# A change to a kernel

A Trainium2 kernel in raw Bass. Each change is traced through the code before it is run; then its result is given, and at the end why.

## The inputs

From the reference program:

~~~python
D_MODEL = 1024
BATCH = 1
SEQ = 512
DEPTH = 2
N_MIXERS = 2
N_LRU_LAYERS = (DEPTH + 1) // 2
N_FOX_LAYERS = DEPTH // 2
EPS = 1e-6
LRU_WIDTH = 1536
LRU_BLOCKS = 12
LRU_BLOCK_W = LRU_WIDTH // LRU_BLOCKS
CONV_WIDTH = 4
LRU_C = 8.0
FOX_HEADS = 16
FOX_HEAD_DIM = 64
FOX_WIDTH = FOX_HEADS * FOX_HEAD_DIM
Q_BLOCK = 128
NEG_INF = -1e30
D_CONV = D_MODEL
CONV_WIDTH_2 = 3
RET_HEADS = 4
RET_QK_DIM = 128
RET_V_DIM = 256
RET_QK = RET_HEADS * RET_QK_DIM
RET_V = RET_HEADS * RET_V_DIM
CHUNK = 128
ROPE_BASE = 10000.0
D_FF = 4 * D_MODEL
MAX_START = 1024
IN_SIZES = (D_CONV, D_CONV, D_CONV, RET_QK, RET_QK, RET_V, RET_V, D_MODEL, D_MODEL)
D_IN = 3 * D_CONV + 2 * RET_QK + 2 * RET_V + 2 * D_MODEL
_drawn_inputs = setup_inputs
def setup_inputs(seed=0):
    out = dict(first_inputs(seed))
    for name, value in second_inputs(seed + 1).items():
        if name != "x":
            out[name + "_2"] = value
    return out
def setup_inputs(seed=0):
    import zlib
    import numpy as np
    out = dict(_drawn_inputs(seed))
    spreads = {}
    factors = {'lru_ba': 8.0,
     'lru_bx': 8.0,
     'ret_norm_2': 7.135,
     'norm_final_2': 8.05,
     'norm_mlp_2': 3.457}
    for name, (base, spread) in spreads.items():
        noise = np.random.default_rng([zlib.crc32(name.encode()), seed]).standard_normal(out[name].shape)
        drawn = base * np.exp(spread * noise) if base else spread * noise
        out[name] = __import__('jax').numpy.asarray(drawn.astype(out[name].dtype))
    for name, factor in factors.items():
        out[name] = (out[name] * factor).astype(out[name].dtype)
    return out
~~~

## The kernel

This version passes the check below. Parts that the changes do not touch are left out, as marked.

~~~python
import math
from contextlib import ExitStack
import numpy as np
import concourse.bass as bass
from concourse import mybir
from concourse.alu_op_type import AluOpType as ALU
F32 = mybir.dt.float32
F32R = mybir.dt.float32r
BF16 = mybir.dt.bfloat16
I32 = mybir.dt.int32
ACT = mybir.ActivationFunctionType
AX_X = mybir.AxisListType.X
P = 128
SEQ = 512
D = 1024
DT = D // P
TT = SEQ // P
EPS = 1e-6
LRU_W = 1536
LT = LRU_W // P
LRU_C = 8.0
CONV1 = 4
HEADS = 16
HD = 64
# ... lines 25 to 31 left out
CB, CC, CU, CQ, CK, CV, CG, CGA, CGB = (int(v) for v in np.cumsum(
    [0, D, D, D, RH * RQK, RH * RQK, RH * RV, RH * RV, D]))
KT = 2
CW = KT * 512
RING = 4
# ... lines 37 to 39 left out
V_NG = 0
# ... lines 41 to 67 left out
class Step:
    def __init__(self, kind, chunks=0, turns=0, incs=None, **args):
        self.kind, self.chunks, self.turns, self.args = kind, chunks, turns, args
        self.incs = incs or {}
class Loop:
    def __init__(self, name, count, body):
        self.name, self.count, self.body = name, count, body
SPLIT = {"a_hi": 4, "a_lo": 4}
# ... lines 76 to 83 stand in the diff
    "forget": {"act_out": 1, "vec": 22},
# ... lines 85 to 91 stand in the diff
    "ret_out": {"act_out": 1, "vec": TT + 7},
    "ret_turn": SPLIT,
    "g": {"act_out": 4},
    "gb": {"act_out": 4},
# ... lines 96 to 98 left out
    "cb": {"vec": 16, **SPLIT},
    "ga": {"act_out": 4},
    "merge": {"vec": 4, **SPLIT},
    "up": {"vec": 4, **SPLIT},
    "final": {"act_out": 1, "vec": 1},
}
STATS = {"stats": 1, "sumsq_read": 1, "vec": 1 + TT}
def schedule():
    def s(kind, chunks=0, turns=0, stats=False, **args):
        incs = dict(INCS[kind])
        if stats:
            for k, v in STATS.items():
                incs[k] = incs.get(k, 0) + v
# ... lines 112 to 131 stand in the diff
                              s("ret_out", 0, 1, hh=0), s("ret_out", 0, 1, hh=1),
                              s("g", 4, 1), s("ret_turn", 0, 1)]),
             Loop("half", 2, [s("gb", 4, 1), s("ret_proj", 4, 1)]),
             Loop("half", 2, [s("cc", 4, 1), s("cu", 4, 1), s("cb", 4, 1), s("ga", 4, 1)]),
             s("merge", 4, 1, j=0), s("merge", 4, 1, j=1), *last_product(4, "m", "mlp"),
             Loop("quarter", 4, [s("up", 4, 1, True, j=0), s("up", 4, 1, j=1),
                                 s("residual", 4, 1, k="y", j=0), s("residual", 4, 1, k="y", j=1)]),
             *norm("next")]
    return lru + fox + [Loop("layer", LAYERS, layer), s("final")]
COUNTED = ("turn", "chunk", "used", "a_hi", "a_lo", "act_out", "vec", "stats", "sumsq_read", "halves")
# ... lines 142 to 148 stand in the diff
    if isinstance(item, Step):
        return step_delta(item)
    total = {k: 0 for k in COUNTED}
# ... lines 152 to 155 left out
class Tally:
    def __init__(self):
        self.fixed = {k: 0 for k in COUNTED}
        self.loops = []
        self.mark = {}
        self.fresh_stats = False
    def value(self, name, plus=0, times=1):
        out = times * self.fixed[name] + plus
        for _, var, per in self.loops:
            if per[name]:
                out = var * (times * per[name]) + out
        return out
# ... lines 168 to 186 left out
def build(nc, stream, xT, vecs, consts, positions, outT, cum_dram):
# ... lines 188 to 191 left out
    with ctx:
# ... lines 193 to 228 left out
        xc = area(0, LT, SEQ)
        u_pad = area(LT * SEQ, 4, SEQ + CONV1 - 1)
        at = LT * SEQ + 4 * (SEQ + CONV1 - 1)
# ... lines 232 to 270 left out
        raw_loaded = [sem(f"raw_loaded{i}") for i in range(RING)]
# ... lines 272 to 275 left out
        evacuated = sem("evacuated")
        a_hi = sem("a_hi")
        a_lo = sem("a_lo")
        act_out = sem("act_out")
        vec = sem("vec")
# ... lines 281 to 304 left out
        def _(sp):
# ... lines 306 to 313 left out
            with sp.Fori(1, rounds) as r:
                for slot in range(RING):
                    sp.wait_ge(lo_ready, r * RING + (slot - RING + 1))
                    sp.dma_start(w_raw[:, slot, :], stream[r * RING + slot, :, :])\
                        .then_inc(raw_loaded[slot], 16)
            for c in range(rounds * RING, n_chunks + AHEAD):
                sp.wait_ge(lo_ready, c - RING + 1)
                sp.dma_start(w_raw[:, c % RING, :], stream[c, :, :]).then_inc(raw_loaded[c % RING], 16)
# ... lines 322 to 326 left out
        def _(pool):
            T = Tally()
            for item in steps:
                if isinstance(item, Step) and item.kind == "forget":
                    pool.wait_ge(vec, T.value("vec", item.incs["vec"]))
# ... lines 332 to 340 left out
                for k, v in delta(item).items():
                    T.fixed[k] += v
        @block.tensor
        def _(pe):
            T = Tally()
            def begin_turn(plus=0):
                wait(pe, evacuated, T.value("turn", 4 * (plus - 1), 4))
                if T.fresh_stats:
                    pe.wait_ge(sumsq_read, T.value("stats"))
# ... lines 350 to 356 stand in the diff
                        statistics(4 - set_)
# ... lines 358 to 368 stand in the diff
                                w = slice(kt * 512, kt * 512 + 512)
                                t = slice(n * P, n * P + P)
                                pe.matmul(out, a_h[:, t], w_hi[:, slot, w], start=first, stop=False)
                                pe.matmul(out, a_h[:, t], w_lo[:, slot, w], start=False, stop=False)
                                mm = pe.matmul(out, a_l[:, t], w_hi[:, slot, w], start=False, stop=last)
                            else:
                                w = slice(kt * 512 + n * P, kt * 512 + n * P + P)
                                pe.matmul(out, w_hi[:, slot, w], a_h, start=first, stop=False)
                                pe.matmul(out, w_hi[:, slot, w], a_l, start=False, stop=False)
# ... lines 378 to 384 stand in the diff
                wait(pe, evacuated, T.value("turn", 0, 4))
                pe.matmul(bank[set_ + 3][:, :], ones[:, :], sumsq[:, :], start=True, stop=True)\
                    .then_inc(stats_ready, 1)
            def h_tile(k):
                return h_hi[:, k, :], h_lo[:, k, :]
            def h_ready(k):
                pe.wait_ge(a_lo, T.mark["h0" if k < DT // 2 else "h1"] + (k % (DT // 2) + 1))
            def norm(step):
                if step.args["part"] == 0:
                    T.mark["h0"] = T.value("a_lo")
                else:
                    T.mark["h1"] = T.value("a_lo")
                    T.mark["sumsq"] = T.value("vec", DT // 2)
            def enter(step):
                T.mark["h0"] = T.value("a_lo", -DT)
                T.mark["h1"] = T.value("a_lo", -DT // 2)
# ... lines 401 to 408 stand in the diff
                set_ = begin_turn()
                pe.wait_ge(a_lo, T.mark["xc", b])
                pe.wait_ge(lo_ready, T.value("chunk", 1))
                for n in range(4):
                    blk, which = n // 2, n % 2
                    w = slice((2 * which + blk) * P, (2 * which + blk) * P + P)
                    y = xc_slot(b, 2 * half + blk)
                    pe.matmul(bank[set_ + n][:, :], w_hi[:, slot, w], y_hi[:, y, :], start=True, stop=False)
                    pe.matmul(bank[set_ + n][:, :], w_hi[:, slot, w], y_lo[:, y, :], start=False, stop=False)
                    pe.matmul(bank[set_ + n][:, :], w_lo[:, slot, w], y_hi[:, y, :], start=False, stop=True)\
                        .then_inc(bank_ready, 1)
# ... lines 420 to 429 stand in the diff
                        pe.wait_ge(a_lo, T.value("a_lo"))
                product(step, lambda k: (y_hi[:, slot(k), :], y_lo[:, slot(k), :]),
                        ready if step.kind == "residual" else all_ready)
            def forget(step):
                set_ = begin_turn()
                slot = T.fixed["chunk"] % RING
                pe.wait_ge(lo_ready, T.value("chunk", 1))
                for k in range(DT):
                    h_ready(k)
                    w = slice(k * P, k * P + P)
# ... lines 440 to 445 left out
            def attention(step):
                pe.wait_ge(evacuated, T.value("turn", 0, 4))
# ... lines 448 to 451 left out
                def scores(hh):
                    rows = slice(HD * (hh % 2), HD * (hh % 2) + HD)
# ... lines 454 to 463 left out
                def turn(hh):
# ... lines 465 to 468 left out
                    for j in range(TT):
                        for t in range(j, TT):
                            at = P * t * (t + 1) // 2 + P * j
# ... lines 472 to 475 left out
                def values(hh):
                    rows = slice(HD * (hh % 2), HD * (hh % 2) + HD)
# ... lines 478 to 481 left out
                    for j in range(TT):
                        at, n = tri(j)
# ... lines 484 to 495 left out
            def ret_scores(step):
                hh = step.args["hh"]
                set_ = begin_turn()
# ... lines 499 to 504 left out
            def ret_out(step):
                hh = step.args["hh"]
                set_ = begin_turn()
                pe.wait_ge(evacuated, T.value("turn", -4, 4))
                for t in range(TT):
                    for j in range(t + 1):
                        at = tri(j)[0] + (t - j) * P
                        mm = pe.matmul(bank[set_ + t][:, 0:RV], st[:, hh, at:at + P],
                                       rv[:, j, hh * RV:hh * RV + RV], start=j == 0, stop=j == t)
                    mm.then_inc(bank_ready, 1)
            def ret_turn(step):
                set_ = begin_turn()
                pe.wait_ge(evacuated, T.value("turn", -4, 4))
                for n in range(4):
                    hh, f = n // 2, n % 2
                    for t in range(TT):
                        mm = pe.transpose(bank[set_ + n][:, t * P:t * P + P],
# ... lines 522 to 528 stand in the diff
            def nothing(step):
                pass
            def prep(step):
                pe.wait_ge(inputs_in, 64)
                pe.wait_ge(consts_ready, CONSTS)
# ... lines 534 to 540 stand in the diff
            T.walk(pe, steps, lambda step: kinds[step.kind](step))
        def split_slots(T, step):
            for n in range(AHEAD, AHEAD + step.chunks):
                yield n, (T.fixed["chunk"] + n) % RING
        @block.scalar
# ... lines 546 to 554 stand in the diff
                    loaded = 16 * ((T.fixed["chunk"] + n) // RING + 1)
                    for _, var, per in T.loops:
                        loaded = var * (16 * per["chunk"] // RING) + loaded
                    act.wait_ge(raw_loaded[slot], loaded)
                    A.activation(w_hi[:, slot, :], w_raw[:, slot, :], ACT.Copy).then_inc(hi_ready, 1)
            def join():
                wait(act, evacuated, T.value("turn", 0, 4))
                for s, name in ((vec, "vec"), (a_lo, "a_lo"), (act_out, "act_out"), (a_hi, "a_hi")):
                    wait(act, s, T.value(name))
            def banks(n, plus=0):
                act.wait_ge(bank_ready, T.value("turn", 4 * plus + n + 1, 4))
            def statistics(step):
                act.wait_ge(stats_ready, T.value("stats", 1))
                set_ = 4 * (T.fixed["turn"] % 2)
                if step.kind != "forget":
                    set_ = 4 - set_
                A.activation(rms[:, :], bank[set_ + 3][:, :], ACT.Sqrt, scale=1.0 / D,
                             bias=eps_t[:, 0:1]).then_inc(sumsq_read, 1)
            def hi(n, src, slot):
                A.activation(y_hi[:, slot, :], src, ACT.Copy).then_inc(a_hi, 1)
# ... lines 575 to 581 left out
            def rates(step):
                act.wait_ge(rates_v, 1)
                A.activation(small[:, 0:LT], small[:, 0:LT], ACT.Exp, scale=-1.0).then_inc(rates_a, 1)
# ... lines 585 to 590 left out
            def norm(step):
                first = T.fixed["turn"] == 0
                for i in range(DT // 2):
                    k = step.args["part"] * DT // 2 + i
                    if first:
                        act.wait_ge(x_in[k], 16)
                    A.activation(h_hi[:, k, :], x[:, k, :], ACT.Copy, scale=gain_column(step, k))\
                        .then_inc(a_hi, 1)
                    square(k, i)
                    if first and k < AHEAD - 1:
                        act.wait_ge(raw_loaded[k + 1], 16)
                        A.activation(w_hi[:, k + 1, :], w_raw[:, k + 1, :], ACT.Copy).then_inc(hi_ready, 1)
            def square(k, i, before=0):
# ... lines 604 to 620 stand in the diff
                set_ = 4 * (T.fixed["turn"] % 2)
                if first == 0:
                    act.wait_ge(rates_v, RATES_V)
                for q in range(2):
                    for n, (to, bias) in enumerate(((g_r, V_BA), (g_i, V_BX))):
                        banks(2 * q + n)
                        A.activation(to[:, q, :], bank[set_ + 2 * q + n][:, :], ACT.Sigmoid,
                                     bias=vec_t[:, bias + first + q:bias + first + q + 1]).then_inc(act_out, 1)
                act.wait_ge(act_out, T.value("act_out", 4))
                for to, scale, func in ((g_t, rate, ACT.Tanh), (g_d, rate_m2, ACT.Exp)):
# ... lines 631 to 636 stand in the diff
                for n in range(4):
                    act.wait_ge(evacuated, T.value("turn", n + 1, 4))
                    A.activation(tile(n), tile(n), func).then_inc(act_out, 1)
            def split_vec(tile, slot, first):
                for n in range(4):
                    act.wait_ge(vec, T.value("vec", first(n)))
                    hi(n, tile(n), slot(n))
            def lru_gate(step):
                b = step.args["b"]
                in_place(lambda n: gate_t(b, n), ACT.Silu)
            def gate_mul(step):
                b = step.args["b"]
                split_vec(lambda n: gate_t(b, n), lambda n: 4 * b + n, lambda n: n + 1)
# ... lines 650 to 653 left out
            def forget(step):
                act.wait_ge(vec, T.value("vec", 1 + TT + 2))
                A.activation(ft(1), ft(1), ACT.Exp, scale=-1.0).then_inc(act_out, 1)
            def attention(step):
                def heads(count, plus=0):
                    return T.value("halves", plus, count * HEADS // 2)
                def exps(hh):
# ... lines 661 to 663 left out
                    for t in range(TT):
                        act.wait_ge(max_ready, heads(8, 8 * hh + 2 * t + 2))
                        at = P * t * (t + 1) // 2
# ... lines 667 to 669 left out
                def copies(hh):
                    if hh:
                        act.wait_ge(o_ready, heads(1, hh))
                    for j in range(2):
                        act.wait_ge(turned, heads(3, 3 * hh + j + 1))
                        at, n = tri(j)
                        A.activation(probs_t[:, at:at + n], turned_bank(j)[:, 0:n], ACT.Copy)\
# ... lines 677 to 679 left out
                    if hh + 1 < HEADS // 2:
                        exps(hh + 1)
                    copies(hh)
# ... lines 683 to 695 stand in the diff
            def final(step):
                act.wait_ge(norm_ready, 2)
                take_root()
            def trig(step):
                act.wait_ge(vec, T.value("vec", 10))
                A.activation(sin_t, area(1024, SEQ), ACT.Sin, scale=pcol[:, 1:2]).then_inc(act_out, 1)
                act.wait_ge(vec, T.value("vec", 19))
                A.activation(cos_t, area(1536, SEQ), ACT.Sin).then_inc(act_out, 1)
            def qk_step(step):
                vb = 1 + TT
                set_ = 4 * (T.fixed["turn"] % 2)
                for n in range(4):
                    banks(n)
                    if n >= 2:
                        act.wait_ge(vec, T.value("vec", vb + 2 + 2 * (n - 1)))
                    for a, b in ((0, RQK // 2), (RQK // 2, 0)):
                        A.activation(swap[a:a + RQK // 2, n % 2, :], bank[set_ + n][b:b + RQK // 2, :],
                                     ACT.Copy).then_inc(act_out, 1)
            def ret_out(step):
                act.wait_ge(vec, T.value("vec", TT + 6))
                A.activation(small[:, 72:76], small[:, 64:68], ACT.Sqrt, scale=1.0 / RV, bias=eps_t[:, 0:1])\
                    .then_inc(act_out, 1)
            def ret_turn(step):
                half = T.var("half")
                for n in range(4):
                    act.wait_ge(evacuated, T.value("turn", n + 1, 4))
# ... lines 722 to 734 left out
            def merge(step):
                j = step.args["j"]
                split_vec(lambda n: ga_t[:, 4 * j + n, :], lambda n: 8 + n if j == 0 else n, lambda n: n + 1)
# ... lines 738 to 744 stand in the diff
                     "ret_turn": ret_turn, "g": g_step, "gb": gb_step, "ga": ga_step, "cb": cb_step,
# ... lines 746 to 752 stand in the diff
                    kinds[step.kind](step)
            T.walk(act, steps, emit)
        @block.vector
        def _(dve):
# ... lines 757 to 763 left out
            def join():
                wait(dve, evacuated, T.value("turn", 0, 4))
                for s, name in ((vec, "vec"), (a_lo, "a_lo"), (act_out, "act_out"), (a_hi, "a_hi")):
                    wait(dve, s, T.value(name))
            def banks(n, plus=0):
                dve.wait_ge(bank_ready, T.value("turn", 4 * plus + n + 1, 4))
            def got(n):
                dve.wait_ge(vec, T.value("vec", n))
            def read(n):
                dve.wait_ge(evacuated, T.value("turn", n + 1, 4))
            def acted(n):
                dve.wait_ge(act_out, T.value("act_out", n))
            def the_bank(n):
                return bank[4 * (T.fixed["turn"] % 2) + n]
            def evacuate(tile):
                for n in range(4):
                    banks(n)
                    V.tensor_tensor(tile(n), the_bank(n)[:, :], rms[:, :], ALU.mult).then_inc(evacuated, 1)
            def split_lo(tile, slot):
                for n in range(4):
                    dve.wait_ge(a_hi, T.value("a_hi", n + 1))
                    V.tensor_tensor(y_lo[:, slot(n), :], tile(n), y_hi[:, slot(n), :].bitcast(F32),
                                    ALU.subtract).then_inc(a_lo, 1)
            def statistics():
                dve.wait_ge(sumsq_read, T.value("stats", 1))
# ... lines 789 to 794 left out
            def prep(step):
# ... lines 796 to 798 left out
                V.memset(u_pad[:, :, 0:CONV1 - 1], 0.0).then_inc(consts_ready, 1)
# ... lines 800 to 808 left out
            def rates(step):
# ... lines 810 to 837 left out
            def lo_of_h(k, i, gain):
                dve.wait_ge(a_hi, T.value("a_hi", i + 1))
                V.scalar_tensor_tensor(out=h_lo[:, k, :], in0=x[:, k, :], scalar=gain,
                                       in1=h_hi[:, k, :].bitcast(F32), op0=ALU.mult,
                                       op1=ALU.subtract).then_inc(a_lo, 1)
            def add_square(k, square, last):
                acted(square)
                if k == 0:
                    V.tensor_copy(sumsq[:, :], xsq[:, 0, :]).then_inc(vec, 1)
                else:
                    got(last)
                    V.tensor_tensor(sumsq[:, :], sumsq[:, :], xsq[:, k % 2, :], ALU.add)\
                        .then_inc(vec, 1)
            def norm(step):
                first = T.fixed["turn"] == 0
                for i in range(DT // 2):
                    k = step.args["part"] * DT // 2 + i
                    lo_of_h(k, i, gain_column(step, k))
                    add_square(k, i + 1, i)
# ... lines 857 to 872 stand in the diff
                                               scalar=vec_t[:, col:col + 1], in1=xc[:, 4 * b + n, :],
# ... lines 874 to 883 stand in the diff
                V.scalar_tensor_tensor(out=g_t, in0=g_d, scalar=2.0, in1=g_d, op0=ALU.subtract,
                                       op1=ALU.mult).then_inc(vec, 1)
# ... lines 886 to 895 stand in the diff
            def times_and_split(tile, other, slot):
                for n in range(4):
                    V.tensor_tensor(tile(n), tile(n), other(n), ALU.mult).then_inc(vec, 1)
                split_lo(tile, slot)
            def lru_gate(step):
                evacuate(lambda n: gate_t(step.args["b"], n))
            def gate_mul(step):
                b = step.args["b"]
                times_and_split(lambda n: gate_t(b, n), lambda n: xc[:, 4 * b + n, :], lambda n: 4 * b + n)
            def residual(step):
                j = step.args["j"]
                for n in range(4):
                    banks(n)
                    V.tensor_tensor(x[:, 4 * j + n, :], the_bank(n)[:, :], x[:, 4 * j + n, :], ALU.add)\
                        .then_inc(evacuated, 1)
            def forget(step):
# ... lines 912 to 917 left out
                V.tensor_tensor(ft(0), the_bank(0)[0:HEADS, :], rms[0:HEADS, :], ALU.mult).then_inc(evacuated, 4)
# ... lines 919 to 942 left out
            def fq_step(step):
                for n in range(4):
                    banks(n)
                    V.scalar_tensor_tensor(out=fq[:, n, :], in0=the_bank(n)[:, :], scalar=HD ** -0.5,
                                           in1=rms[:, :], op0=ALU.mult, op1=ALU.mult).then_inc(evacuated, 1)
            def v_step(step):
                to = v_tok if step.args["to"] == "fox" else rv
                for t in range(TT):
                    banks(t)
                    V.tensor_scalar(to[:, t, :], the_bank(t)[:, :], rms_col[:, t:t + 1], None, ALU.mult)\
                        .then_inc(evacuated, 1)
            def attention(step):
# ... lines 955 to 967 left out
                def normalise(hh):
# ... lines 969 to 972 left out
                    for t in range(TT):
                        at = P * t * (t + 1) // 2
# ... lines 975 to 977 left out
                def copies(hh):
# ... lines 979 to 981 left out
                    at, n = tri(2)[0], 3 * P
                    V.tensor_copy(probs_t[:, at:at + n], bank[6][:, 0:n]).then_inc(turned_vec, 1)
                def output(hh):
                    rows = slice(HD * (hh % 2), HD * (hh % 2) + HD)
                    dve.wait_ge(o_ready, heads(1, hh + 1))
                    V.tensor_copy(fq[rows, hh // 2, :], bank[7][rows, :]).then_inc(o_copied, 1)
# ... lines 988 to 999 left out
            def fox_gate(step):
                half = T.var("half")
                evacuate(lambda n: fox_t[:, n, :])
# ... lines 1003 to 1013 stand in the diff
                scaled(0)
                for k in range(DT):
# ... lines 1016 to 1022 stand in the diff
                got(1)
                for k in range(DT):
                    V.scalar_tensor_tensor(out=x[:, k, :], in0=x[:, k, :], scalar=vec_t[:, V_NF + k:V_NF + k + 1],
                                           in1=rms[:, :], op0=ALU.mult, op1=ALU.mult).then_inc(out_ready, 1)
            def trig(step):
# ... lines 1028 to 1050 left out
            def qk_step(step):
                vb = 1 + TT
# ... lines 1053 to 1055 left out
                for n in range(4):
                    acted(2 * n + 2)
                    V.tensor_tensor(swap[:, n % 2, :], swap[:, n % 2, :], sin_r, ALU.mult).then_inc(vec, 1)
                    V.tensor_tensor(qk[:, n, :], the_bank(n)[:, :], cos_r, ALU.mult).then_inc(evacuated, 1)
# ... lines 1060 to 1062 left out
            def ret_scores(step):
                hh = step.args["hh"]
                half = T.var("half")
                for j in range(TT):
                    at, n = tri(j)
                    banks(j)
                    V.scalar_tensor_tensor(out=st[:, hh, at:at + n], in0=the_bank(j)[:, 0:n],
                                           scalar=RQK ** -0.5, in1=decay[:, half * 2 + hh, 0:n],
                                           op0=ALU.mult, op1=ALU.mult).then_inc(evacuated, 1)
            def ret_out(step):
# ... lines 1073 to 1092 left out
                for t in range(TT):
                    V.tensor_scalar(st[:, hh, t * RV:t * RV + RV], the_bank(t)[:, 0:RV],
                                    small[:, 60 + t:61 + t], small[:, 76 + t:77 + t],
                                    ALU.subtract, ALU.mult).then_inc(evacuated, 1)
            def layer_column(at):
                return vec_t[:, bass.ds(T.var("layer") * L_COLS + at, 1)]
            def ret_turn(step):
                half = T.var("half")
                for n in range(4):
                    banks(n)
                    col = vec_t[:, bass.ds(T.var("layer") * L_COLS + (half * 4 + (V_LAYER + L_RN + n)), 1)]
                    V.scalar_tensor_tensor(out=sg[:, n, :], in0=the_bank(n)[:, :], scalar=col, in1=sg[:, n, :],
                                           op0=ALU.mult, op1=ALU.mult).then_inc(evacuated, 1)
# ... lines 1106 to 1114 left out
            def ret_proj(step):
                half = T.var("half")
                for n in range(4):
                    banks(n)
                    m = m_t[:, half * 4 + n, :]
                    V.tensor_tensor(m, the_bank(n)[:, :], m, ALU.mult).then_inc(evacuated, 1)
# ... lines 1121 to 1123 left out
            def cu_step(step):
                for n in range(4):
# ... lines 1126 to 1128 left out
                    V.tensor_tensor(tmp2[:, n % 2, :], the_bank(n)[:, :], rms[:, :], ALU.mult).then_inc(evacuated, 1)
# ... lines 1130 to 1132 left out
            def cb_step(step):
                half = T.var("half")
                for pair in range(2):
                    vb = 8 * pair
                    if pair:
                        dve.wait_ge(a_lo, T.value("a_lo", 2))
# ... lines 1139 to 1150 left out
                    for q in range(2):
# ... lines 1152 to 1154 left out
                        V.tensor_tensor(tmp2[:, q, :], the_bank(n)[:, :], tmp2[:, q, :], ALU.mult)\
                            .then_inc(evacuated, 1)
# ... lines 1157 to 1159 left out
                    for q in range(2):
                        n = 2 * pair + q
                        dve.wait_ge(a_hi, T.value("a_hi", n + 1))
                        V.tensor_tensor(y_lo[:, half * 4 + n, :], tmp2[:, q, :],
                                        y_hi[:, half * 4 + n, :].bitcast(F32), ALU.subtract).then_inc(a_lo, 1)
            def merge(step):
                j = step.args["j"]
                for n in range(4):
                    banks(n)
                    g = ga_t[:, 4 * j + n, :]
                    V.tensor_tensor(g, the_bank(n)[:, :], g, ALU.mult).then_inc(evacuated, 1)
# ... lines 1171 to 1175 left out
            def up(step):
                evacuate(lambda n: up_t[:, n, :])
                for n in range(4):
                    read(n)
                    V.scalar_tensor_tensor(out=up_t[:, n, :], in0=up_t[:, n, :], scalar=0.0, in1=up_t[:, n, :],
                                           op0=ALU.max, op1=ALU.mult).then_inc(vec, 1)
                split_lo(lambda n: up_t[:, n, :], lambda n: 4 * step.args["j"] + n)
            kinds = {"prep": prep, "norm": norm, "x": x_step, "gates": gates, "lru_gate": lru_gate,
# ... lines 1184 to 1190 stand in the diff
            def emit(step):
# ... lines 1192 to 1197 stand in the diff
                kinds[step.kind](step)
            T.walk(dve, steps, emit)
def order_of_weights(lru_w_in, lru_wa, lru_wx, lru_w_out, fox_w_in, fox_w_out, w_in, w_conv_out,
                     w_ret_out, w_o, w_up, w_down):
    def group(w, columns, rows=None):
        w = w[rows] if rows is not None else w
        cols = np.concatenate([w[:, a:a + n] for a, n in columns], axis=1)
        return cols.reshape(-1, KT, P, 512).transpose(0, 2, 1, 3).reshape(-1, P, CW)
    out = []
    for kind, args in flat_order():
        b = args.get("b", 0)
# ... lines 1209 to 1225 stand in the diff
            out.append(group(w_o[layer], [(512 * j, 512)]))
        elif kind == "residual":
            q = args["quarter"]
            out.append(group(w_down[layer], [(512 * j, 512)], slice(1024 * q, 1024 * q + 1024)))
        elif kind == "forget":
            w = np.zeros((D, P), fox_w_in.dtype)
            w[:, 0:HEADS] = fox_w_in[:, 4 * D:]
            out.append(w.reshape(DT, P, P).transpose(1, 0, 2).reshape(1, P, CW))
        elif kind in ("fq", "fk", "fox_gate") or (kind == "v" and "layer" not in args):
            at = {"fq": 0, "fk": D, "v": 2 * D, "fox_gate": 3 * D}[kind]
# ... lines 1236 to 1238 left out
        elif kind in ("v", "g", "gb", "cc", "cu", "cb", "ga"):
            at = {"v": CV, "g": CG, "gb": CGB, "cc": CC, "cu": CU, "cb": CB, "ga": CGA}[kind]
# ... lines 1241 to 1260 left out
    half = RQK // 2
# ... lines 1262 to 1297 left out
    args = [nc.dram_tensor(f"in_{k}", v.shape, mybir.dt.from_np(v.dtype), kind="ExternalInput").ap()
            for k, v in arrays.items()]
# ... lines 1300 to 1304 left out
~~~

## The check

Each version is built for the chip and then run in the instruction-level simulator with its race detector on. The run must end, and the outputs must be finite and agree with the reference within bounds. A version can fail by a data race, a semaphore race, a deadlock, NaN or inf, wrong values, a read of memory that it has not written, or a refusal by the build. The simulator fills memory that was never written with NaN and refuses most reads of bytes that still belong to an earlier tile. The race detector takes semaphore waits and drains, with what follows from them, as order. Queue order serves between TensorE's matmuls and transposes, except in the row-tile case below; on another engine it does not order a compute instruction's write after an earlier compute instruction's read, whatever the distance. It also counts as data races, when nothing orders them, two engines on one PSUM bank and 32-partition quadrant, reads included; two matmuls from different row tiles of one tiling mode into one bank and quadrant; and two Pool instructions in which different Q7 cores both read or both write the same 16 partitions, the cores being counted from each operand's start partition. A wait on an engine's compute instruction covers its earlier compute instructions. Most reads of SBUF or PSUM bytes last written under another tensor's name are refused, padding included.

## Change 1, to the kernel above

~~~diff
--- before.py
+++ after.py
@@ -76,8 +76,11 @@
 INCS = {
     "prep": {}, "rates": {}, "enter": {},
     "norm": {"a_hi": DT // 2, "a_lo": DT // 2, "act_out": DT // 2, "vec": DT // 2},
-    "x": {"act_out": 4, "vec": 12, **SPLIT},
-    "gates": {"act_out": 9, "vec": 7},
+    "x": {},
+    "conv": {"act_out": 4, "vec": 12, **SPLIT},
+    "gates": {"act_out": 8},
+    "input_gate": {"act_out": 1, "vec": 4},
+    "scan": {"vec": 3},
     "lru_gate": {"act_out": 4},
     "gate_mul": {"vec": 4, **SPLIT},
     "residual": {},
@@ -85,7 +88,8 @@
     "fq": {}, "fk": {}, "v": {},
     "attention": {},
     "fox_gate": {"act_out": 4, "vec": 4, **SPLIT},
-    "renorm": {"act_out": 2 * DT + 1, "vec": 3 * DT + 1, "a_hi": DT, "a_lo": DT},
+    "squares": {"act_out": DT // 2, "vec": DT // 2},
+    "renorm": {"act_out": DT + DT // 2 + 1, "vec": 2 * DT + DT // 2 + 1, "a_hi": DT, "a_lo": DT},
     "trig": {"act_out": 2, "vec": 19},
     "qk": {"act_out": 8, "vec": 10},
     "ret_scores": {},
@@ -112,20 +116,35 @@
         return Step(kind, chunks, turns, incs, stats=stats, **args)
     def norm(gain):
         return [s("norm", gain=gain, part=0), s("norm", gain=gain, part=1)]
-    def last_product(chunks, k, gain):
+    def open_and_close(kind, *between, chunks=4, stats=False, **args):
+        n = chunks // 2
+        return [s(kind, n, 0, part="open", **args), *between,
+                s(kind, n, 1, stats, part="close", **args)]
+    def last_product(chunks, k, gain, **args):
         first, second = norm(gain)
-        return [s("residual", chunks, 1, k=k, j=0), first, s("residual", chunks, 1, k=k, j=1), second]
+        return [s("residual", chunks, 1, k=k, j=0, **args), first,
+                s("residual", chunks, 1, k=k, j=1, **args), second]
+    def gates(n):
+        at = {"b": n // 2, "half": n % 2}
+        return s("gates", 1, 1, **at), s("input_gate", **at), s("scan", **at)
+    g = [gates(n) for n in range(6)]
     lru = [s("prep"), *norm(V_NG),
-           s("x", 4, 1, True, b=0), s("rates"), s("x", 4, 1, b=1), s("gates", 1, 1, b=0, half=0),
-           s("x", 4, 1, b=2), s("gates", 1, 1, b=0, half=1),
-           s("lru_gate", 4, 1, b=0), s("gate_mul", b=0), s("gates", 1, 1, b=1, half=0),
-           s("lru_gate", 4, 1, b=1), s("gates", 1, 1, b=1, half=1), s("gate_mul", b=1),
-           s("lru_gate", 4, 1, b=2), s("gates", 1, 1, b=2, half=0), s("gates", 1, 1, b=2, half=1),
-           s("gate_mul", b=2), *last_product(LT // KT, "lru", V_NG + DT)]
+           *open_and_close("x", s("rates"), stats=True, b=0),
+           *open_and_close("x", s("conv", b=0), b=1),
+           g[0][0], *open_and_close("x", g[0][1], s("conv", b=1), b=2), g[0][2],
+           g[1][0], *open_and_close("lru_gate", g[1][1], s("conv", b=2), b=0), g[1][2],
+           g[2][0], *open_and_close("lru_gate", g[2][1], s("gate_mul", b=0), b=1), g[2][2],
+           g[3][0], *open_and_close("lru_gate", g[3][1], b=2), g[3][2],
+           g[4][0], s("residual", 2, 1, k="lru", b=0, j=0), g[4][1], s("gate_mul", b=1),
+           s("residual", 2, 1, k="lru", b=0, j=1), g[4][2],
+           g[5][0], s("residual", 2, 1, k="lru", b=1, j=0), g[5][1],
+           s("residual", 2, 1, k="lru", b=1, j=1), g[5][2],
+           s("gate_mul", b=2), *last_product(2, "lru", V_NG + DT, b=2)]
     fox = [s("forget", 1, 1, True),
            Loop("half", 2, [s("fq", 4, 1), s("fk", 4, 1), s("v", 4, 1, to="fox"), s("attention"),
                             s("fox_gate", 4, 1)]),
-           s("residual", 4, 1, k="y", j=0), s("trig"), s("residual", 4, 1, k="y", j=1), s("renorm")]
+           s("residual", 4, 1, k="y", j=0), s("squares"), s("trig"),
+           s("residual", 4, 1, k="y", j=1), s("renorm")]
     layer = [s("enter"),
              Loop("half", 2, [s("qk", 4, 1, True), s("v", 4, 1, to="ret"),
                               s("ret_scores", 0, 1, hh=0), s("ret_scores", 0, 1, hh=1),
@@ -142,7 +161,7 @@
 def step_delta(step):
     out = {k: step.incs.get(k, 0) for k in COUNTED}
     out["turn"], out["chunk"] = step.turns, step.chunks
-    out["used"] = max(step.chunks - 1, 0)
+    out["used"] = step.chunks if step.args.get("part") == "open" else max(step.chunks - 1, 0)
     out["halves"] = step.kind == "attention"
     return out
 def delta(item):
@@ -350,7 +369,9 @@
                     T.fresh_stats = False
                 return 4 * ((T.fixed["turn"] + plus) % 2)
             def product(step, tile, ready=None, tokens_out=False):
-                set_ = begin_turn()
+                part = step.args.get("part")
+                set_ = 4 * (T.fixed["turn"] % 2) if part == "close" else begin_turn()
+                k_at = KT * step.chunks if part == "close" else 0
                 for c in range(step.chunks):
                     slot = (T.fixed["chunk"] + c) % RING
                     if step.args["stats"] and c == step.chunks - 1:
@@ -358,11 +379,12 @@
                         T.fresh_stats = True
                     pe.wait_ge(lo_ready, T.value("chunk", c + 1))
                     for kt in range(KT):
-                        k = KT * c + kt
+                        k = k_at + KT * c + kt
                         if ready:
                             ready(k)
                         a_h, a_l = tile(k)
-                        first, last = k == 0, k == KT * step.chunks - 1
+                        first = k == 0
+                        last = part != "open" and c == step.chunks - 1 and kt == KT - 1
                         for n in range(4):
                             out = bank[set_ + n][:, :]
                             if tokens_out:
@@ -378,7 +400,7 @@
                                 mm = pe.matmul(out, w_lo[:, slot, w], a_h, start=False, stop=last)
                             if last:
                                 mm.then_inc(bank_ready, 1)
-                    if c < step.chunks - 1:
+                    if c < step.chunks - 1 or part == "open":
                         mm.then_inc(chunk_used, 1)
             def statistics(set_):
                 pe.wait_ge(vec, T.mark["sumsq"])
@@ -401,8 +423,10 @@
                 T.mark["sumsq"] = T.value("vec")
             def of_h(step):
                 product(step, h_tile, h_ready, tokens_out=step.kind == "v")
-                if step.kind == "x":
-                    T.mark["xc", step.args["b"]] = T.value("a_lo", 4)
+            def conv(step):
+                T.mark["xc", step.args["b"]] = T.value("a_lo", 4)
+            def gate_mul(step):
+                T.mark["y", step.args["b"]] = T.value("a_lo")
             def gates(step):
                 b, half = step.args["b"], step.args["half"]
                 slot = T.fixed["chunk"] % RING
@@ -420,10 +444,15 @@
             def of_y(step):
                 first = step.args.get("j", 0) == 0
                 n_k = KT * step.chunks
+                lru = step.args.get("k") == "lru"
                 def slot(k):
+                    if lru:
+                        return 4 * step.args["b"] + k
                     return (8 + k if k < 4 else k - 4) if step.args.get("k") == "m" else k
                 def ready(k):
-                    if first:
+                    if lru:
+                        pe.wait_ge(a_lo, T.mark["y", step.args["b"]] + (k + 1))
+                    elif first:
                         pe.wait_ge(a_lo, T.value("a_lo", k + 1 - n_k))
                 def all_ready(k):
                     if first and k == 0:
@@ -522,7 +551,7 @@
                                           st[:, hh, t * RV + f * P:t * RV + f * P + P], ident[:, :])
                     mm.then_inc(bank_ready, 1)
             def whole_norm(step):
-                pe.wait_ge(vec, T.value("vec", DT if step.kind == "renorm" else 0))
+                pe.wait_ge(vec, T.value("vec", DT // 2 if step.kind == "renorm" else 0))
                 pe.wait_ge(evacuated, T.value("turn", 0, 4))
                 pe.matmul(bank[4 * (T.fixed["turn"] % 2)][:, :], ones[:, :], sumsq[:, :], start=True, stop=True)\
                     .then_inc(norm_ready, 1)
@@ -534,7 +563,8 @@
             kinds = {"prep": prep, "norm": norm, "x": of_h, "gates": gates, "lru_gate": of_h,
                      "residual": of_y, "forget": forget, "fq": of_h, "fk": of_h, "v": of_h,
                      "attention": attention, "fox_gate": of_h, "renorm": whole_norm, "trig": nothing,
-                     "rates": nothing, "enter": enter, "gate_mul": nothing,
+                     "rates": nothing, "enter": enter, "gate_mul": gate_mul, "conv": conv,
+                     "input_gate": nothing, "scan": nothing, "squares": nothing,
                      "qk": of_h, "ret_scores": ret_scores, "ret_out": ret_out, "ret_turn": ret_turn,
                      "g": of_h, "gb": of_h, "ret_proj": of_y, "cc": of_h, "cu": of_h, "cb": of_h,
                      "ga": of_h, "merge": of_y, "up": of_h, "final": whole_norm}
@@ -546,9 +576,13 @@
         def _(act):
             T = Tally()
             A = nc.scalar
+            part_before = [None]
             def split_ahead(step):
+                opened = part_before[0] == "open"
+                if step.chunks:
+                    part_before[0] = step.args.get("part")
                 for n, slot in split_slots(T, step):
-                    if n == RING - 1:
+                    if n == RING - 1 and not opened:
                         wait(act, bank_ready, T.value("turn", 0, 4))
                     else:
                         act.wait_ge(chunk_used, T.value("used", n - RING + 1))
@@ -604,17 +638,15 @@
                 if i >= 2:
                     act.wait_ge(vec, T.value("vec", before + i - 1))
                 A.activation(xsq[:, i % 2, :], x[:, k, :], ACT.Square).then_inc(act_out, 1)
-            def x_step(step):
+            def conv(step):
                 b = step.args["b"]
-                vb = 1 + TT if step.args["stats"] else 0
                 for n in range(4):
                     col = V_CW + (CONV1 - 1) * LT + 4 * b + n
                     bias = V_CBIAS + 4 * b + n
-                    act.wait_ge(evacuated, T.value("turn", n + 1, 4))
                     A.activation(xc[:, 4 * b + n, :], u_pad[:, n, CONV1 - 1:], ACT.Identity,
                                  scale=vec_t[:, col:col + 1], bias=vec_t[:, bias:bias + 1]).then_inc(act_out, 1)
                 for n in range(4):
-                    act.wait_ge(vec, T.value("vec", vb + 8 + n + 1))
+                    act.wait_ge(vec, T.value("vec", 8 + n + 1))
                     hi(n, xc[:, 4 * b + n, :], xc_slot(b, n))
             def gates(step):
                 first = 4 * step.args["b"] + 2 * step.args["half"]
@@ -631,6 +663,7 @@
                     for q in range(2):
                         A.activation(to[:, q, :], g_r[:, q, :], func, scale=scale[:, first + q:first + q + 1])\
                             .then_inc(act_out, 1)
+            def input_gate(step):
                 act.wait_ge(vec, T.value("vec", 2))
                 A.activation(g_t, g_t, ACT.Sqrt, scale=-1.0).then_inc(act_out, 1)
             def in_place(tile, func):
@@ -683,13 +716,17 @@
             def take_root():
                 A.activation(rms[:, :], bank[4 * (T.fixed["turn"] % 2)][:, :], ACT.Sqrt, scale=1.0 / D,
                              bias=eps_t[:, 0:1]).then_inc(act_out, 1)
+            def squares(step):
+                for k in range(DT // 2):
+                    square(k, k)
             def renorm(step):
-                for k in range(DT):
-                    square(k, k)
+                for k in range(DT // 2, DT):
+                    square(k, k - DT // 2)
                 act.wait_ge(norm_ready, 1)
                 take_root()
+                at = DT // 2 + 1
                 for k in range(DT):
-                    act.wait_ge(vec, T.value("vec", DT + 1 + 2 * k + 1 if k == 0 else DT + 1 + 2 * k))
+                    act.wait_ge(vec, T.value("vec", at + 1 if k == 0 else at + 2 * k))
                     A.activation(h_hi[:, k, :], x[:, k, :], ACT.Copy,
                                  scale=vec_t[:, V_LAYER + L_MIX + k:V_LAYER + L_MIX + k + 1]).then_inc(a_hi, 1)
                     A.activation(xsq[:, k % 2, :], x[:, k, :], ACT.Square).then_inc(act_out, 1)
@@ -738,7 +775,10 @@
             def up(step):
                 vb = 1 + TT if step.args["stats"] else 0
                 split_vec(lambda n: up_t[:, n, :], lambda n: 4 * step.args["j"] + n, lambda n: vb + n + 1)
+            def x_step(step):
+                pass
             kinds = {"prep": prep, "norm": norm, "x": x_step, "gates": gates, "lru_gate": lru_gate,
+                     "conv": conv, "input_gate": input_gate, "squares": squares,
                      "forget": forget, "attention": attention, "fox_gate": fox_gate,
                      "renorm": renorm, "trig": trig, "qk": qk_step, "ret_out": ret_out,
                      "rates": rates, "gate_mul": gate_mul,
@@ -746,7 +786,7 @@
                      "merge": merge, "up": up, "final": final}
             def emit(step):
                 split_ahead(step)
-                if step.kind in kinds:
+                if step.kind in kinds and step.args.get("part") != "open":
                     join()
                     if step.args["stats"]:
                         statistics(step)
@@ -857,16 +897,15 @@
                     if first and k < AHEAD - 1:
                         first_lo(k + 1)
             def x_step(step):
+                evacuate(lambda n: u_pad[:, n, CONV1 - 1:])
+            def conv(step):
                 b = step.args["b"]
-                vb = 1 + TT if step.args["stats"] else 0
-                evacuate(lambda n: u_pad[:, n, CONV1 - 1:])
                 for tap in range(1, CONV1):
                     for n in range(4):
                         if tap == 1:
                             acted(n + 1)
-                            read(n)
                         else:
-                            got(vb + 4 * (tap - 2) + n + 1)
+                            got(4 * (tap - 2) + n + 1)
                         col = V_CW + (CONV1 - 1 - tap) * LT + 4 * b + n
                         at = CONV1 - 1 - tap
                         V.scalar_tensor_tensor(out=xc[:, 4 * b + n, :], in0=u_pad[:, n, at:at + SEQ],
@@ -874,10 +913,10 @@
                                                op0=ALU.mult, op1=ALU.add).then_inc(vec, 1)
                 split_lo(lambda n: xc[:, 4 * b + n, :], lambda n: xc_slot(b, n))
             def gates(step):
-                blk = 4 * step.args["b"] + 2 * step.args["half"]
                 acted(4)
                 dve.sem_inc(evacuated, 4)
-                acted(8)
+            def input_gate(step):
+                blk = 4 * step.args["b"] + 2 * step.args["half"]
                 V.scalar_tensor_tensor(out=g_d, in0=g_d, scalar=1.0, in1=g_t, op0=ALU.add,
                                        op1=ALU.mult).then_inc(vec, 1)
                 got(1)
@@ -886,10 +925,10 @@
                 V.tensor_tensor(g_i, g_i, xc[:, blk:blk + 2, :], ALU.mult).then_inc(vec, 1)
                 got(2)
                 V.tensor_scalar(g_d, g_d, -1.0, 1.0, ALU.mult, ALU.add).then_inc(vec, 1)
-                got(3)
-                acted(9)
+            def scan(step):
+                blk = 4 * step.args["b"] + 2 * step.args["half"]
                 V.tensor_tensor(g_i, g_i, g_t, ALU.mult).then_inc(vec, 1)
-                got(5)
+                got(1)
                 for q in range(2):
                     V.tensor_tensor_scan(xc[:, blk + q, :], g_d[:, q, :], g_i[:, q, :], 0.0,
                                          ALU.mult, ALU.add).then_inc(vec, 1)
@@ -1003,11 +1042,12 @@
                 acted(4)
                 times_and_split(lambda n: fox_t[:, n, :], lambda n: fq[:, n, :], lambda n: half * 4 + n)
             def renorm(step):
-                for k in range(DT):
-                    add_square(k, k + 1, k)
-                acted(DT + 1)
+                half = DT // 2
+                for i in range(half):
+                    add_square(half + i, i + 1, i)
+                acted(half + 1)
                 V.reciprocal(rms[:, :], rms[:, :]).then_inc(vec, 1)
-                got(DT + 1)
+                got(half + 1)
                 def scaled(k):
                     V.scalar_tensor_tensor(out=x[:, k, :], in0=x[:, k, :], scalar=vec_t[:, V_FG + k:V_FG + k + 1],
                                            in1=rms[:, :], op0=ALU.mult, op1=ALU.mult).then_inc(vec, 1)
@@ -1016,7 +1056,10 @@
                     if k + 1 < DT:
                         scaled(k + 1)
                     lo_of_h(k, k, vec_t[:, V_LAYER + L_MIX + k:V_LAYER + L_MIX + k + 1])
-                    add_square(k, DT + 1 + k + 1, DT + 1 + 2 * k + 1)
+                    add_square(k, half + 1 + k + 1, half + 1 + 2 * k + 1)
+            def squares(step):
+                for k in range(DT // 2):
+                    add_square(k, k + 1, k)
             def final(step):
                 acted(1)
                 V.reciprocal(rms[:, :], rms[:, :]).then_inc(vec, 1)
@@ -1184,7 +1227,8 @@
                      "residual": residual, "forget": forget, "fq": fq_step,
                      "fk": lambda step: evacuate(lambda n: fk[:, n, :]), "v": v_step,
                      "attention": attention, "fox_gate": fox_gate, "renorm": renorm, "trig": trig,
-                     "rates": rates, "gate_mul": gate_mul,
+                     "rates": rates, "gate_mul": gate_mul, "conv": conv, "input_gate": input_gate,
+                     "scan": scan, "squares": squares,
                      "qk": qk_step, "ret_scores": ret_scores, "ret_out": ret_out, "ret_turn": ret_turn,
                      "g": g_step, "gb": gb_step, "ret_proj": ret_proj, "cc": cc_step, "cu": cu_step,
                      "cb": cb_step, "ga": ga_step, "merge": merge, "up": up, "final": final}
@@ -1192,6 +1236,8 @@
                 if step.kind not in kinds:
                     return
                 split_ahead(step)
+                if step.args.get("part") == "open":
+                    return
                 join()
                 if step.args["stats"]:
                     statistics()
@@ -1209,17 +1255,18 @@
         half = args.get("half", 0)
         layer = args.get("layer", 0)
         j = args.get("j", 0)
+        rows = {"open": slice(0, D // 2), "close": slice(D // 2, D)}.get(args.get("part"))
         if kind == "x":
-            out.append(group(lru_w_in, [(512 * b, 512)]))
+            out.append(group(lru_w_in, [(512 * b, 512)], rows))
         elif kind == "gates":
             blocks = slice(4 * b + 2 * half, 4 * b + 2 * half + 2)
             both = np.concatenate([lru_wa[blocks], lru_wx[blocks]])
             out.append(np.zeros((1, P, CW), np.float32))
             out[-1][0, :, 0:4 * P] = both.transpose(1, 0, 2).reshape(P, 4 * P)
         elif kind == "lru_gate":
-            out.append(group(lru_w_in, [(LRU_W + 512 * b, 512)]))
+            out.append(group(lru_w_in, [(LRU_W + 512 * b, 512)], rows))
         elif kind == "residual" and args["k"] == "lru":
-            out.append(group(lru_w_out, [(512 * j, 512)]))
+            out.append(group(lru_w_out, [(512 * j, 512)], slice(512 * b, 512 * b + 512)))
         elif kind == "residual" and "layer" not in args:
             out.append(group(fox_w_out, [(512 * j, 512)]))
         elif kind == "residual" and args["k"] == "m":
~~~

### Trace

1. Hunks in order.
 - INCS: `x` becomes {}, with `conv`, `input_gate`, `scan` and `squares` split out; `renorm` counts are reduced.
 - schedule: open/close halves, a split LRU output projection, a new order.
 - step_delta: `used` for open.
 - PE product: `set_`, `k_at`, `first`, `last`, `chunk_used`. PE marks `("xc", b)` and `("y", b)`, `of_y` slots and waits, `whole_norm` count, kinds.
 - ACT: `split_ahead`, conv, input_gate, squares/renorm, kinds, emit.
 - DVE: x, conv, gates, input_gate, scan, renorm, squares, kinds, emit.
 - Host: weight row slices.

2. Counts. Old `gates` had act_out 9 and vec 7. Now `gates` makes 4 sigmoids + 4 Tanh/Exp = 8, and `input_gate` one Sqrt. On DVE `input_gate` makes g_d, g_t, g_i, g_d = 4, and `scan` one product and two scans = 3. `conv` is 4 Identity, 12 taps, 4 hi, 4 lo. All agree with INCS. A close with stats has only STATS, and `conv` drops `vb`, which matches.

3. Do open and close use one bank set? Close takes `4 * (T.fixed["turn"] % 2)`. Open has 0 turns, and the steps between (rates, conv, input_gate, gate_mul) have 0 turns, so it is the same set. Open runs k 0..3; close has k_at = 2·2 = 4, so k 4..7. `first = k == 0` holds only in open, so one `start=True` opens each bank. `last` holds only at close c=1, kt=1, giving four bank_ready increments per turn. No matmul into that set stands between. The Trainium skill's PSUM page says a second first_mm in a bank and quadrant would clear the bits; the only other matmul here, `statistics(4 - set_)`, goes to the other set (bank 7 at turn 0).

4. Bank 7 is then reused by open b=1 (turn 1, set 4). `begin_turn` sees `T.fresh_stats` and waits sumsq_read ≥ 1, which ACT raises in the close of b=0, before its split for open b=1. That order holds.

5. Weight ring. Old rule: n=3 waits bank_ready of the prior turn, n=4 waits used+1. For open: n=3 waits the prior turn's banks, n=4 the first chunk_used of open. Open raises chunk_used twice, and `used` is 2. For close: `opened` is true, since zero-chunk steps do not touch `part_before`, so n=3 waits used+0, which includes both open chunks; n=4 waits close chunk 0, which increments because c < 1. After close, n=3 is again bank_ready. A two-chunk residual has n=3,4 and used 1. AHEAD is on a left-out line; the starting offsets of these waits are unchanged.

6. Totals: chunks before were 12+6+12+12 = 42, and now 12+6+12+6·2 = 42. Turns before were 14, now 3+6+3+6 = 18. Both even, so `T.fixed["turn"] % 2` at forget and in later loops keeps its value, and ring slots keep theirs.

7. conv lost `read(n)` and ACT's evacuated wait. What orders u_pad? Both engines enter conv through join, which waits evacuated ≥ 4·turn: conv b=0 runs at turn 1, hence ≥ 4, all four writes. The next writer, close b=1, joins vec and act_out including conv's 12 and 4, so all readers are finished. conv b=1 and b=2 repeat this before close x b=2 and close lru_gate b=0.

8. conv taps: `got(4*(tap-2)+n+1)` orders the chain on xc; ACT waits vec 8+n+1, the last tap of n. The PE mark is T.value("a_lo", 4) at conv, before a_lo moves, so gates waits the full four. conv b=0 precedes g0 and g1, b=1 precedes g2, b=2 precedes g4.

9. Gate buffers are single. scan lost `got(3)` and `acted(9)`: its join covers vec +4 and act_out +1. Inside, `got(1)` follows the g_i product. gates n+1 on ACT joins vec including the 3 of scan n, so g_r, g_i, g_t and g_d are free. gates lost `acted(8)`, but input_gate's join includes all 8. In input_gate, g_d is rewritten after `got(2)`, when g_t's reader of g_d is done; ACT's Sqrt waits vec 2.

10. scan overwrites xc[blk], read earlier by conv splits and by input_gate's product: join covers a_hi, a_lo and vec.

11. gate_mul b=0 comes after scan 1, b=1 after scan 3, b=2 after scan 5, so their xc rows are scanned. It writes y slots 4b..4b+3. Could PE still read these as xc splits? The readers g(2b) and g(2b+1) have evacuated turns that join covers. `xc_slot` is left out; the old order had gate_mul b=0 ahead of the b=1 gates and gate_mul b=1 ahead of the b=2 gates, so the new order adds no later overlap of that kind.

12. lru_gate b=2 now closes before gate_mul b=1, so gate tiles b=1 and b=2 live together. `gate_t(b, n)` is defined on a left-out line, with b as an argument. One shared buffer would break; two alternating ones would not, because gate_mul b=0 stands before close b=1. The printed lines do not show a conflict.

13. Residuals: four k of slot 4b+k, rows 512b..512b+511, two chunks, columns 512j. The six partial products sum all 1536 rows for both halves, accumulated into x in place; each residual joins evacuated first. PE waits mark ("y", b)+k+1. For b=2, j=1 the norm between adds a_lo, but the mark is absolute. h is computed already, so changing x early disturbs no lru_gate product.

14. Deadlock at residual b=0, j=0: ACT's n=4 waits for PE's residual chunk 0; PE needs y0 (done much earlier) and evacuated through two turns back. No cycle. At open b=2, turn 3, PE needs evacuated ≥ 8, from close b=1; DVE's gates needs only ACT's earlier sigmoids. At x open b=0, PE needs h and lo_ready only; rates follows on ACT and DVE in the same order.

15. squares: k 0..3, vec 1..4; ACT k≥2 waits vec k−1, the add that read that xsq slot. renorm: adds 4..7 are vec 1..4, PE waits vec 4, root is act_out 5, reciprocal vec 5, scaled(0) 6, scaled(1) 7, add 0 is 8, scaled(2) 9. ACT waits 6, 7, 9; `add_square` waits act_out 6+k and vec 6+2k, so 8 for k=1. Totals are act_out 13 and vec 21, as declared.

16. sumsq now lives across trig, whose body is largely left out; the printed part uses area(1024), area(1536), sin_t, cos_t and pcol. No clash is visible.

17. Host: open takes rows 0..511, close 512..1023, two chunks each, matching k. New kinds carry no chunks, as gate_mul and rates did.

18. Weighing: every count, join and bank use on the printed lines closes. The riskiest new access is close continuing the open accumulation, closed by zero turns in between and `first = k == 0`. Remaining doubt is hidden aliasing of gate_t or of trig's scratch. The forecast is that the version passes.

Verdict before the run: it passes the check (chance of passing: 82 in 100).

### Result

The version deadlocked.

~~~text
DeadlockException: Deadlock detected!
simulate(): machine quiescent with 5 timeline(s) still parked — deadlock:
  Core 0: ACT waits for an instruction of its own.
  The program has branches, so an instruction said to be still to come may never run.
  Core 0: ACT is stuck at I-5021 (EventSemaphore, just before kernel.py:668): act_out (Sem121) is 33 and must be >= 37. ACT I-5022 (Activation, kernel.py:668) would add 1, but comes 2 instructions after this wait, on the same engine; 123 more instructions would add to it.
  Core 0: DVE is stuck at I-7488 (EventSemaphore, just before kernel.py:920): act_out (Sem121) is 33 and must be >= 37. ACT I-5022 (Activation, kernel.py:668) would add 1, but comes 2 instructions after I-5021, where ACT is stuck; 123 more instructions would add to it.
  Core 0: PL is stuck at I-129 (DMACopy, kernel.py:352): vec (Sem122) is 44 and must be >= 138. DVE I-7489 (TensorScalarPtr, kernel.py:920) would add 1, but comes 1 instruction after I-7488, where DVE is stuck; 237 more instructions would add to it.
  Core 0: PE is stuck at I-625 (EventSemaphore, just before kernel.py:398): evacuated (Sem118) is 20 and must be >= 24. DVE I-7542 (TensorTensor, kernel.py:821) would add 1, but comes 29 instructions after I-7488, where DVE is stuck; 152 more instructions would add to it.
  Core 0: SP is stuck at I-11056 (FusedRegOps, just before kernel.py:336): lo_ready (Sem115) is 19 and must be >= 20. DVE I-7533 (TensorTensor, kernel.py:802) would add 1, but comes 24 instructions after I-7488, where DVE is stuck; 118 more instructions would add to it.
~~~

## Trying a fix

ACT and DVE stand before the Sqrt and the first product of `input_gate`, in `join`, waiting for act_out 37 while it is 33. The count up to g[1][1] is norms 8, conv b=0 4, gates 8, input_gate 1, conv b=1 4, gates 8: 33. The other 4 come from the open half of `lru_gate` b=0. `open_and_close` builds both halves through `s`, which copies `INCS["lru_gate"]` into each, while `emit` runs the four activations only in the close half. `x` escapes because its entry is now empty. PL, PE and SP wait behind. A repair has to give an open half no increments of these semaphores while keeping its chunks and `used`; `s` is where every engine's tally gets them, so it covers all three `lru_gate` pairs.

~~~diff
--- before.py
+++ after.py
@@ -110,5 +110,5 @@
 def schedule():
     def s(kind, chunks=0, turns=0, stats=False, **args):
-        incs = dict(INCS[kind])
+        incs = {} if args.get("part") == "open" else dict(INCS[kind])
         if stats:
             for k, v in STATS.items():
~~~

With empty incs the join before `input_gate` 1 asks for act_out 33, which is reached, and the close half still declares its four. The open half's chunks, turns and `used` do not come from incs, so the ring waits and bank sets stay. No order is weakened, since an open half touches none of the counted semaphores. What remains is what the deadlock hid: storage behind `gate_t` and `xc_slot` under the new order, and the scratch of `trig`, all on left-out lines. Chance of passing: 79 in 100.

The patched version passed the check.

The run confirms that with no increments declared for an open half the deadlock is gone, and that the storage behind `gate_t`, `xc_slot` and `trig`, which the forecast left open, raises nothing in the check; the patched version was not run on a chip. The patch cures the fault: the tally again equals what is emitted. One reason given before the run was too wide: an open half does raise `chunk_used`, which is counted as `used`; it raises none of the semaphores counted through `incs`. It adds no wait and gives up no part of the change or of its overlap.

## Why change 1 failed

The deciding rule comes from the code: a `wait_ge` passes only once its count has been reached, so a target taken from a tally must not exceed what can be issued without passing that wait. Here ACT alone issues the missing act_out increments, and all of them come after its own wait. Before the change each `lru_gate` was one step, which declared four act_out and issued four through `in_place`. A chip would hang too (not run): the Trainium skill's page on debugging hangs lists unsatisfiable semaphore waits as a cause.

The trace in hindsight. Step 2 fell short. It counted `gates`, `input_gate`, `scan` and `conv` rightly and said "All agree with INCS", but never counted `lru_gate`, an old kind whose entry `"lru_gate": {"act_out": 4}` is unchanged while its steps doubled. It checked close with stats, not open. Step 3 noted that open has 0 turns and did not ask what else open adds to the tally.

`incs = dict(INCS[kind])`, `out = {k: step.incs.get(k, 0) for k in COUNTED}` and the `!= "open"` test in ACT's `emit`, read together, show the mismatch.

Step 9 then relied on the act_out total in `join` being right, and step 14 looked for cycles among engines, so a wait above any count that can be reached before it was missed. The claim in step 18 that every count closes is false, and the access it called riskiest was not where the fault lay. The sums in steps 6 and 15 stand.

To carry over. When one step of a counted schedule is split into two of the same kind, check for each half and each semaphore that the increments declared for it equal those its emitters issue, including kinds whose table entry did not change.
